# Reworked end of the last layer: final RMS norm sum, gain and rstd scaling, weight-ring ending, and the GpSimd layer loop unrolled

A Trainium2 kernel in raw Bass, reviewed for correctness before it was run.

## The reference

~~~python
import math
import jax, jax.numpy as jnp
from jax import lax
import numpy as np
D_MODEL = 2048
BATCH = 1
SEQ = 256
DEPTH = 2
DEC_BATCH = 8
DEC_SEQ = 4
PAST_LEN = 2048
PAGE_SIZE = 128
MIX_WIDTH = D_MODEL
SWA_WIDTH = MIX_WIDTH // 2
RET_WIDTH = MIX_WIDTH - SWA_WIDTH
SWA_HEADS = 8
SWA_KV_HEADS = 2
SWA_HEAD_DIM = SWA_WIDTH // SWA_HEADS
WINDOW = 128
BLOCK = WINDOW
RET_HEADS = 4
RET_KEY_DIM = RET_WIDTH // RET_HEADS
RET_VAL_DIM = RET_WIDTH // RET_HEADS
RET_CHUNK = 128
ROPE_BASE = 10000.0
N_BUCKETS = 32
MAX_DISTANCE = 128
EPS = 1e-6
_FF_RAW = -(-8 * D_MODEL // 3)
D_FF = -(-_FF_RAW // 256) * 256
_SEG = (SWA_HEADS * SWA_HEAD_DIM, SWA_KV_HEADS * SWA_HEAD_DIM, SWA_KV_HEADS * SWA_HEAD_DIM,
        RET_HEADS * RET_KEY_DIM, RET_HEADS * RET_KEY_DIM, RET_HEADS * RET_VAL_DIM, RET_WIDTH)
IN_COLS = sum(_SEG)
SPLITS = tuple(int(s) for s in np.cumsum(_SEG)[:-1])
kernel_name = "hymba_swa_sink_retention_decode_step"
def _rmsnorm(x, g):
    xf = x.astype(jnp.float32)
    y = xf * lax.rsqrt(jnp.mean(xf * xf, axis=-1, keepdims=True) + EPS)
    return (y * g.astype(jnp.float32)).astype(x.dtype)
def _t5_bucket(dist):
    n = jnp.maximum(dist, 0)
    max_exact = N_BUCKETS // 2
    nf = jnp.maximum(n, 1).astype(jnp.float32)
    large = max_exact + (jnp.log(nf / max_exact) / math.log(MAX_DISTANCE / max_exact)
                         * (N_BUCKETS - max_exact)).astype(jnp.int32)
    large = jnp.minimum(large, N_BUCKETS - 1)
    return jnp.where(n < max_exact, n, large)
def _rotary(x, pos):
    half = x.shape[-1] // 2
    inv = 1.0 / (ROPE_BASE ** jnp.linspace(0.0, 1.0, half, dtype=jnp.float32))
    ang = pos.astype(jnp.float32)[:, None] * inv[None, :]
    cos = jnp.cos(ang)[None, :, None, :]
    sin = jnp.sin(ang)[None, :, None, :]
    xf = x.astype(jnp.float32)
    x1, x2 = xf[..., :half], xf[..., half:]
    return jnp.concatenate([x1 * cos - x2 * sin, x1 * sin + x2 * cos], axis=-1)
def _log_gamma():
    return jnp.log(1.0 - jnp.exp2(-5.0 - jnp.arange(RET_HEADS, dtype=jnp.float32)))
def _project(xn, w_in, pos):
    B, T, _ = xn.shape
    h = jnp.einsum('btd,dc->btc', xn, w_in)
    q_s, k_s, v_s, q_r, k_r, v_r, g_r = jnp.split(h, SPLITS, axis=-1)
    q_s = q_s.reshape(B, T, SWA_HEADS, SWA_HEAD_DIM)
    k_s = k_s.reshape(B, T, SWA_KV_HEADS, SWA_HEAD_DIM)
    v_s = v_s.reshape(B, T, SWA_KV_HEADS, SWA_HEAD_DIM)
    q_r = _rotary(q_r.reshape(B, T, RET_HEADS, RET_KEY_DIM), pos)
    k_r = _rotary(k_r.reshape(B, T, RET_HEADS, RET_KEY_DIM), pos) * (RET_KEY_DIM ** -0.5)
    v_r = v_r.reshape(B, T, RET_HEADS, RET_VAL_DIM).astype(jnp.float32)
    return q_s, k_s, v_s, q_r, k_r, v_r, g_r
def _swa_attend(q, k, v, q_pos, k_pos, sinks, rel_bias):
    B, NB, Q, H, hd = q.shape
    K = k.shape[2]
    G = H // SWA_KV_HEADS
    qg = q.reshape(B, NB, Q, SWA_KV_HEADS, G, hd)
    s = jnp.einsum('bnqkgd,bnjkd->bnkgqj', qg, k).astype(jnp.float32) * (hd ** -0.5)
    delta = q_pos[:, :, None] - k_pos[:, None, :]
    valid = (delta >= 0) & (delta < WINDOW) & (k_pos[:, None, :] >= 0)
    bias = rel_bias.astype(jnp.float32)[_t5_bucket(delta)]
    bias = bias.transpose(0, 3, 1, 2).reshape(NB, SWA_KV_HEADS, G, Q, K)
    s = jnp.where(valid[None, :, None, None], s + bias[None], -1e30)
    sink = sinks.astype(jnp.float32).reshape(SWA_KV_HEADS, G)[None, None, :, :, None, None]
    m = jnp.maximum(jnp.max(s, axis=-1, keepdims=True), sink)
    p = jnp.exp(s - m)
    p = p / (jnp.sum(p, axis=-1, keepdims=True) + jnp.exp(sink - m))
    o = jnp.einsum('bnkgqj,bnjkd->bnqkgd', p.astype(v.dtype), v)
    return o.reshape(B, NB, Q, H * hd)
def _retention_chunk(state, q, k, v):
    C = q.shape[1]
    lg = _log_gamma()
    idx = jnp.arange(C, dtype=jnp.float32)
    diff = idx[:, None] - idx[None, :]
    dmask = jnp.where(diff[None] >= 0, jnp.exp(jnp.maximum(diff, 0.0)[None] * lg[:, None, None]), 0.0)
    s = jnp.einsum('bnhd,bmhd->bhnm', q, k) * dmask[None]
    o = jnp.einsum('bhnm,bmhv->bnhv', s, v)
    q_decay = jnp.exp((idx[:, None] + 1.0) * lg[None, :])
    o = o + jnp.einsum('bnhd,bhdv->bnhv', q, state) * q_decay[None, :, :, None]
    k_decay = jnp.exp((C - 1.0 - idx)[:, None] * lg[None, :])
    new_state = (jnp.exp(C * lg)[None, :, None, None] * state
                 + jnp.einsum('bmhd,bmhv->bhdv', k * k_decay[None, :, :, None], v))
    return new_state, o
def _retention_prompt(q, k, v):
    B, S, H, dk = q.shape
    dv = v.shape[-1]
    nc = S // RET_CHUNK
    def to_chunks(a):
        return a.reshape(B, nc, RET_CHUNK, H, a.shape[-1]).transpose(1, 0, 2, 3, 4)
    s0 = jnp.zeros((B, H, dk, dv), jnp.float32)
    s_fin, o = lax.scan(lambda st, xs: _retention_chunk(st, *xs), s0,
                        (to_chunks(q), to_chunks(k), to_chunks(v)))
    o = o.transpose(1, 0, 2, 3, 4).reshape(B, S, H, dv)
    return o, s_fin
def _mix_out(x, o_swa, o_ret, g_r, w_o):
    B, T = x.shape[:2]
    o_ret = o_ret * lax.rsqrt(jnp.mean(o_ret * o_ret, axis=-1, keepdims=True) + EPS)
    o_ret = o_ret.reshape(B, T, RET_WIDTH) * jax.nn.silu(g_r.astype(jnp.float32))
    cat = jnp.concatenate([o_swa.astype(x.dtype), o_ret.astype(x.dtype)], axis=-1)
    return x + jnp.einsum('btc,cd->btd', cat, w_o)
def _ffn(x, g, w_gate_up, w_down):
    xn = _rmsnorm(x, g)
    a, b = jnp.split(jnp.einsum('btd,df->btf', xn, w_gate_up), 2, axis=-1)
    return x + jnp.einsum('btf,fd->btd', jax.nn.silu(a) * b, w_down)
def setup_inputs(seed: int = 0) -> dict:
    key = jax.random.key(seed)
    ks = jax.random.split(key, 16)
    f32 = jnp.float32
    kv_shape = (DEPTH, DEC_BATCH, WINDOW, SWA_KV_HEADS, SWA_HEAD_DIM)
    return {
        "x_prompt": jax.random.normal(ks[0], (BATCH, SEQ, D_MODEL), f32),
        "x_sample": jax.random.normal(ks[1], (DEC_BATCH, DEC_SEQ, D_MODEL), f32),
        "cache_k_win": jax.random.normal(ks[2], kv_shape, f32),
        "cache_v_win": jax.random.normal(ks[3], kv_shape, f32),
        "state_ret": 0.5 * jax.random.normal(ks[4], (DEPTH, DEC_BATCH, RET_HEADS, RET_KEY_DIM, RET_VAL_DIM), f32),
        "rel_bias": 0.5 * jax.random.normal(ks[5], (N_BUCKETS, SWA_HEADS), f32),
        "w_in": jax.random.normal(ks[6], (DEPTH, D_MODEL, IN_COLS), f32) * D_MODEL ** -0.5,
        "sinks": 0.5 * jax.random.normal(ks[7], (DEPTH, SWA_HEADS), f32),
        "w_o": jax.random.normal(ks[8], (DEPTH, MIX_WIDTH, D_MODEL), f32) * MIX_WIDTH ** -0.5,
        "norm_mix": 1.0 + 0.05 * jax.random.normal(ks[9], (DEPTH, D_MODEL), f32),
        "norm_ffn": 1.0 + 0.05 * jax.random.normal(ks[10], (DEPTH, D_MODEL), f32),
        "w_gate_up": jax.random.normal(ks[11], (DEPTH, D_MODEL, 2 * D_FF), f32) * D_MODEL ** -0.5,
        "w_down": jax.random.normal(ks[12], (DEPTH, D_FF, D_MODEL), f32) * D_FF ** -0.5,
        "norm_final": 1.0 + 0.05 * jax.random.normal(ks[13], (D_MODEL,), f32),
    }
def reference(x_prompt, x_sample, cache_k_win, cache_v_win, state_ret, rel_bias, w_in, sinks,
              w_o, norm_mix, norm_ffn, w_gate_up, w_down, norm_final):
    B, S, _ = x_prompt.shape
    DB, T, _ = x_sample.shape
    nblk = S // BLOCK
    pos_p = jnp.arange(S, dtype=jnp.int32)
    qpos_p = pos_p.reshape(nblk, BLOCK)
    kpos_p = jnp.concatenate([qpos_p - BLOCK, qpos_p], axis=1)
    pos_s = PAST_LEN + jnp.arange(T, dtype=jnp.int32)
    qpos_s = pos_s[None]
    kpos_s = jnp.concatenate([PAST_LEN - WINDOW + jnp.arange(WINDOW, dtype=jnp.int32), pos_s])[None]
    hp, hs = x_prompt, x_sample
    kp_new, vp_new, rp_new, ks_new, vs_new, rs_new = [], [], [], [], [], []
    for l in range(DEPTH):
        xn = _rmsnorm(hp, norm_mix[l])
        q_s, k_s, v_s, q_r, k_r, v_r, g_r = _project(xn, w_in[l], pos_p)
        kb = k_s.reshape(B, nblk, BLOCK, SWA_KV_HEADS, SWA_HEAD_DIM)
        vb = v_s.reshape(B, nblk, BLOCK, SWA_KV_HEADS, SWA_HEAD_DIM)
        k_band = jnp.concatenate([jnp.concatenate([jnp.zeros_like(kb[:, :1]), kb[:, :-1]], axis=1), kb], axis=2)
        v_band = jnp.concatenate([jnp.concatenate([jnp.zeros_like(vb[:, :1]), vb[:, :-1]], axis=1), vb], axis=2)
        o_swa = _swa_attend(q_s.reshape(B, nblk, BLOCK, SWA_HEADS, SWA_HEAD_DIM), k_band, v_band,
                            qpos_p, kpos_p, sinks[l], rel_bias).reshape(B, S, SWA_WIDTH)
        o_ret, st_p = _retention_prompt(q_r, k_r, v_r)
        hp = _mix_out(hp, o_swa, o_ret, g_r, w_o[l])
        hp = _ffn(hp, norm_ffn[l], w_gate_up[l], w_down[l])
        kp_new.append(k_s[:, S - WINDOW:])
        vp_new.append(v_s[:, S - WINDOW:])
        rp_new.append(st_p.astype(x_prompt.dtype))
        xn = _rmsnorm(hs, norm_mix[l])
        q_s, k_s, v_s, q_r, k_r, v_r, g_r = _project(xn, w_in[l], pos_s)
        k_all = jnp.concatenate([cache_k_win[l].astype(k_s.dtype), k_s], axis=1)
        v_all = jnp.concatenate([cache_v_win[l].astype(v_s.dtype), v_s], axis=1)
        o_swa = _swa_attend(q_s[:, None], k_all[:, None], v_all[:, None], qpos_s, kpos_s,
                            sinks[l], rel_bias).reshape(DB, T, SWA_WIDTH)
        st_s, o_ret = _retention_chunk(state_ret[l].astype(jnp.float32), q_r, k_r, v_r)
        hs = _mix_out(hs, o_swa, o_ret, g_r, w_o[l])
        hs = _ffn(hs, norm_ffn[l], w_gate_up[l], w_down[l])
        ks_new.append(k_all[:, -WINDOW:].astype(cache_k_win.dtype))
        vs_new.append(v_all[:, -WINDOW:].astype(cache_v_win.dtype))
        rs_new.append(st_s.astype(state_ret.dtype))
    y_prompt = _rmsnorm(hp, norm_final)
    y_sample = _rmsnorm(hs, norm_final)
    return (y_prompt, y_sample,
            jnp.stack(kp_new), jnp.stack(vp_new), jnp.stack(rp_new),
            jnp.stack(ks_new), jnp.stack(vs_new), jnp.stack(rs_new))
_drawn_inputs = setup_inputs
def setup_inputs(seed=0):
    import zlib
    import numpy as np
    out = dict(_drawn_inputs(seed))
    spreads = {}
    factors = {'sinks': 6.715}
    for name, (base, spread) in spreads.items():
        noise = np.random.default_rng([zlib.crc32(name.encode()), seed]).standard_normal(out[name].shape)
        drawn = base * np.exp(spread * noise) if base else spread * noise
        out[name] = __import__('jax').numpy.asarray(drawn.astype(out[name].dtype))
    for name, factor in factors.items():
        out[name] = (out[name] * factor).astype(out[name].dtype)
    return out
~~~

## The kernel before

This version passed the check below.

Parts that the change does not touch are left out, as marked.

~~~python
from contextlib import ExitStack
import concourse.bass as bass
from concourse import mybir
F32 = mybir.dt.float32
F32R = mybir.dt.float32r
ACT = mybir.ActivationFunctionType
ALU = mybir.AluOpType
AX = mybir.AxisListType
P = 128
D_MODEL = 2048
DEPTH = 2
NP = 256
DB = 8
DT = 4
NS = DB * DT
T = NP + NS
KT = D_MODEL // P
D_FF = 5632
FT = D_FF // P
HEADS = 8
KV = 2
WIN = 128
RH = 4
EPS = 1e-6
SCALE = float(P) ** -0.5
KSCALE = float(256) ** -0.5
PAIR = 2 * P
IN_K, IN_V, IN_QR, IN_KR, IN_VR, IN_GR = 1024, 1280, 1536, 2560, 3584, 4608
COPIES = P // NS
R_IN, R_O, R_FFN, R_DOWN = 0, 22, 30, 74
ROUNDS = 98
P_IN, P_O, P_FFN, P_DOWN = 0, 22, 30, 74
PAIRS_PER_ACC = 41
FULL = (4, 4, 4, 4)
DOWN_ROUNDS = (FULL, FULL, (4, 4, 2, 2))
CREDIT = 2
LEAD = 3
GLEAD = 6
OWN = 4
XLEN = 3 * P
TABLES = {}
# ... lines 42 to 47 left out
TABLE_COLS = _at
FIRST_COLS = TABLES["cos"][0]
BANK_USES = {
# ... lines 51 to 58 left out
BANK_OF = {n: b for uses in BANK_USES.values() for n, b in uses}
# ... lines 60 to 72 left out
def hybrid_trunk(nc, xT, cache_kT, cache_k, cache_v, state, rel_bias, w_in, sinks, sinksT, w_o, gainsT, w_gate_up,
                 w_down, tables, onehot, yT, new_kp, new_vp, new_rp, new_ks, new_vs, new_rs):
    bias_line = nc.dram_tensor("bias_line", (HEADS, XLEN), F32)
    bias_rows = nc.dram_tensor("bias_rows", (HEADS, P, XLEN), F32)
    with ExitStack() as ctx:
        def sb(name, shape, dt=F32):
            return ctx.enter_context(nc.sbuf_tensor(name, shape, dt))
        def sem(name):
            return ctx.enter_context(nc.semaphore(name))
# ... lines 82 to 150 left out
        ps = ctx.enter_context(nc.psum_tensor("ps", [P, 8, 512], F32))
# ... lines 152 to 232 left out
        waited = sem("waited")
        def multiplied(e, r):
            e.wait_ge(ring_used[3], 2 * r + 3)
        def filled(e, name, layer, group=0):
            e.wait_ge(bank_filled[BANK_OF[name]], use_number(name, layer, group) + 1)
        def free(e, name, layer, group=0):
            e.wait_ge(bank_read[BANK_OF[name]], use_number(name, layer, group) + 1)
        def copied(e, name, layer, group=0):
            e.wait_ge(bank_read[BANK_OF[name]], use_number(name, layer, group) + 2)
        def steady(e):
            e.sem_inc(waited, 1)
# ... lines 244 to 248 left out
        def _(sp):
            sp.dma_start(gains[:], gainsT).then_inc(gains_loaded, 16)
            load_x(sp, 0)
            def load_round(r, w, layer, col, kt0=0, sizes=FULL, chunks=4):
                view = w.rearrange("l (t p) n -> p l t n", p=P)
                kt = kt0
# ... lines 255 to 263 left out
                for n, col in enumerate((IN_K, IN_V)):
                    load_round(r0 + n, w_in, layer, col)
                with sp.Fori(0, 4) as i:
                    load_round(r0 + 2 + i, w_in, layer, i * PAIR)
                with sp.Fori(0, RH) as g:
                    for n, col in enumerate((IN_QR, IN_KR, IN_VR, IN_GR)):
                        load_round(r0 + 6 + g * 4 + n, w_in, layer, g * PAIR + col)
                with sp.Fori(0, 8) as i:
                    load_round(r0 + R_O + i, w_o, layer, i * PAIR)
                with sp.Fori(0, FT // 2) as i:
                    load_round(r0 + R_FFN + i * 2, w_gate_up, layer, i * PAIR)
                    load_round(r0 + R_FFN + i * 2 + 1, w_gate_up, layer, i * PAIR + D_FF)
                with sp.Fori(0, 8) as i:
                    for n, sizes in enumerate(DOWN_ROUNDS):
                        load_round(r0 + R_DOWN + i * 3 + n, w_down, layer, i * PAIR, 16 * n, sizes)
            load_round(DEPTH * ROUNDS, w_in, 0, 0, chunks=2)
        @block.scalar
        def _(act):
            def split(r, j0, j1, sizes=FULL):
                for j in range(j0, j1):
                    s, q, n = j // 2, j % 4, sizes[j // 2] // 2
                    act.wait_ge(raw_loaded[s], r * 16 + 16)
                    act.wait_ge(ring_used[q], 2 * r + j // 4 + 1)
                    nc.scalar.activation(w_hi[q][:, 0:n, :], raw[s][:, n * (j % 2):n * (j % 2) + n, :],
                                         ACT.Copy).then_inc(hi_ready[q], 1)
            def split_on(r, lead=LEAD, next_lead=None):
                split(r, lead, 8)
                split(r + 1, 0, next_lead or lead)
            def pair_hi(t, norm):
                steady(act)
                for c in range(2):
                    ins = nc.scalar.activation(xg_hi[:, bass.ds(t + c, 1), :], x_res[:, bass.ds(t + c, 1), :],
                                               ACT.Copy, scale=gains[:, norm, bass.ds(t + c, 1)])
                ins.then_inc(xg_hi_ready, 1)
            def pair_squares(t, n):
                act.wait_ge(sq_added, n + 1)
                steady(act)
                nc.scalar.activation(pair_tmp[:], x_res[:, bass.ds(t, 2), :], ACT.Square).then_inc(sq_ready, 1)
            def residual_pair(t, norm, n):
                pair_hi(t, norm)
                pair_squares(t, n)
            def rms(name, layer):
                filled(act, name, layer)
                nc.scalar.activation(rstd[:], bank(name, T), ACT.Sqrt, bias=eps,
                                     scale=1.0 / D_MODEL).then_inc(bank_read[BANK_OF[name]], 1)
            def copy_out(dst, name, cols, parts=P, c0=0, done=True):
                ins = nc.scalar.activation(dst, bank(name, cols, parts, c0), ACT.Copy)
                if done:
                    ins.then_inc(bank_read[BANK_OF[name]], 1)
                return ins
            nc.scalar.preload_act_table(ACT.Square)
# ... lines 315 to 326 left out
            act.wait_ge(setup_filled, 1)
            nc.scalar.activation(setup_rows[:, 0:XLEN], ps[0:HEADS, 4, 0:XLEN], ACT.Copy).then_inc(bank_read[4], 1)
            nc.scalar.activation(sink_s[:], ps[:, 5, 0:DEPTH], ACT.Copy).then_inc(bank_read[5], 1)
            act.drain().then_inc(rows_ready, 1)
            for layer in range(DEPTH):
# ... lines 332 to 353 left out
                with act.Fori(0, RH) as g:
# ... lines 355 to 377 left out
                    def normalise(h):
# ... lines 379 to 381 left out
                        nc.scalar.activation(probs[h][:, P:P + NP], probs[h][:, P:P + NP], ACT.Copy,
                                             scale=s[:, 1:2]).then_inc(probs_ready, 1)
                    exponentials(0)
                    split(r + 1, 1, 4)
# ... lines 386 to 429 left out
                    for b in range(2):
                        ins = nc.scalar.activation(kr_tok[:, b, :], bank("kr_tok", PAIR, P, PAIR * b), ACT.Copy,
                                                   scale=table("kdecay")[:, bass.ds(g * 2 + b, 1)])
                    ins.then_inc(bank_read[BANK_OF["kr_tok"]], 1)
                    split(r + 3, 2, 3)
                    filled(act, "kr_copies", layer, g)
                    steady(act)
                    nc.scalar.activation(k_stack[:], bank("kr_copies", PAIR), ACT.Copy,
                                         scale=table("kdecay_s")[:, bass.ds(g, 1)]).then_inc(k_hi_ready, 1)
                    split(r + 3, 3, 5)
                    filled(act, "vr_tok", layer, g)
                    copy_out(vr_tok[:], "vr_tok", 512)
                    filled(act, "vr_copies", layer, g)
                    nc.scalar.activation(v_stack[:], bank("vr_copies", PAIR), ACT.Copy).then_inc(v_hi_ready, 1)
                    split(r + 3, 5, 7)
                    def own_keys(b0, b1):
                        for b in range(b0, b1):
                            if b >= OWN:
                                filled(act, f"st{b - OWN}", layer, g)
                            nc.scalar.activation(k_own[:, b % OWN, :], k_stack[:].bitcast(F32), ACT.Copy,
                                                 scale=table("own_rows")[:, b:b + 1]).then_inc(own_ready, 1)
                    act.wait_ge(k_stacked, done + 1)
                    own_keys(0, OWN)
# ... lines 453 to 468 left out
                    nc.scalar.activation(rot_tmp[:, 0, :], bank("gnorm", T), ACT.Sqrt, bias=eps,
                                         scale=1.0 / PAIR).then_inc(bank_read[BANK_OF["gnorm"]], 1)
                    act.wait_ge(gate_raw, done + 1)
                    nc.scalar.activation(gate[:], gate[:], ACT.Silu).then_inc(gate_ready, 1)
# ... lines 473 to 475 left out
                    nc.scalar.activation(cat_hi[:, bass.ds(g * 2 + HEADS, 2), :], vr[:],
                                         ACT.Copy).then_inc(cat_hi_ready, 1)
                split(r0 + R_O, GLEAD, GLEAD + 1)
                with act.Fori(0, 4) as i:
                    for c in range(2):
                        split_on(r0 + R_O + i * 2 + c, GLEAD + 1)
                        n = layer * 16 + i * 2 + c
                        act.wait_ge(x_new, n + 1)
                        pair_squares(i * 4 + 2 * c, n + 8)
                        pair_hi(i * 4 + 2 * c, layer * 2 + 1)
# ... lines 486 to 489 left out
                nc.scalar.preload_act_table(ACT.Silu)
                def gate_up(i, t_hi, first=False):
                    r = r0 + R_FFN + i * 2
                    n = layer * (FT // 2) + i
                    if not first:
                        split_on(r)
                        split(r + 1, LEAD, 4)
                    act.wait_ge(ffn_gate, n + 1)
                    nc.scalar.activation(pair_tmp[:], pair_tmp[:], ACT.Silu).then_inc(ffn_silu, 1)
                    split(r + 1, GLEAD if first else 4, 8)
                    split(r + 2, 0, LEAD)
                    act.wait_ge(hid_ready32, n + 1)
                    steady(act)
                    nc.scalar.activation(t_hi, pair_tmp[:], ACT.Copy).then_inc(hid_hi_ready, 1)
                gate_up(0, cat_hi[:, 0:2, :], first=True)
                with act.Fori(1, KT // 2) as i:
                    gate_up(i, cat_hi[:, bass.ds(i * 2, 2), :])
                with act.Fori(0, (FT - KT) // 2) as i:
                    gate_up(i + KT // 2, hid_hi[:, bass.ds(i * 2, 2), :])
                split(r0 + R_DOWN, LEAD, LEAD + 1)
                with act.Fori(0, 4) as i:
                    for c in range(2):
                        r = r0 + R_DOWN + i * 6 + 3 * c
                        split(r, LEAD + 1, 8)
                        split(r + 1, 0, 8)
                        split(r + 2, 0, 8, DOWN_ROUNDS[2])
                        split(r + 3, 0, LEAD + 1)
                        n = layer * 16 + 8 + i * 2 + c
                        act.wait_ge(x_new, n + 1)
                        pair_squares(i * 4 + 2 * c, n + 8)
                        pair_hi(i * 4 + 2 * c, layer * 2 + 2)
            rms("rms_mix", DEPTH)
            for i in range(4):
                act.wait_ge(y_ready, 4 * i + 4)
                act.dma_start(yT.rearrange("(t p) n -> p t n", p=P)[:, 4 * i:4 * i + 4, :],
                              x_res[:, 4 * i:4 * i + 4, :]).then_inc(out_stored, 16)
            act.wait_ge(out_stored, 64)
        @block.vector
        def _(dve):
            def split(r, j0, j1, sizes=FULL):
                for j in range(j0, j1):
                    s, q, n = j // 2, j % 4, sizes[j // 2] // 2
                    dve.wait_ge(hi_ready[q], 2 * r + j // 4 + 1)
                    nc.vector.tensor_tensor(w_lo[q][:, 0:n, :], raw[s][:, n * (j % 2):n * (j % 2) + n, :],
                                            w_hi[q][:, 0:n, :].bitcast(F32),
                                            ALU.subtract).then_inc(split_ready[q], 1)
            def split_on(r, lead=LEAD, next_lead=None):
                split(r, lead, 8)
                split(r + 1, 0, next_lead or lead)
            def lo_of_pair(t, norm, n):
                dve.wait_ge(xg_hi_ready, n + 1)
                for c in range(2):
                    ins = nc.vector.scalar_tensor_tensor(
# ... lines 543 to 563 left out
            nc.vector.tensor_tensor(setup_squares[:, 3 * KT // 4:, :], x_res[:, 3 * KT // 4:, :],
                                    x_res[:, 3 * KT // 4:, :], ALU.mult).then_inc(sq_ready, KT // 2)
            dve.wait_ge(consts_loaded, 16)
            for layer in range(DEPTH):
# ... lines 568 to 585 left out
                with dve.Fori(0, RH) as g:
                    done = layer * RH + g
                    r = r0 + 6 + g * 4
                    def scores(h):
# ... lines 590 to 596 left out
                        nc.vector.scalar_tensor_tensor(probs[h][:, P:P + NP], bank(f"s{h}", NP, P, P), SCALE,
                                                       biasT[:, h, :], ALU.mult,
                                                       ALU.add).then_inc(bank_read[BANK_OF[f"s{h}"]], 1)
                        dve.drain()
                        nc.vector.tensor_reduce(s[:, 0:1], probs[h][:, 0:P], AX.X, ALU.max)
                        nc.vector.tensor_reduce(s[:, 1:2], probs[h][:, P:P + NP], AX.X, ALU.max)
                        dve.drain()
                        nc.vector.tensor_scalar(s[:, 2:4], s[:, 0:2], s[:, 10:11], -1.0, ALU.max,
                                                ALU.mult).then_inc(negmax_ready, 1)
                    def invert_sum(h):
                        dve.wait_ge(exp_ready, done * 2 + h + 1)
# ... lines 608 to 610 left out
                        nc.vector.reciprocal(s[:, 0:2], s[:, 8:10]).then_inc(sum_inverted, 1)
                    def rotate(x, a, r, scale, r_split):
                        multiplied(dve, r)
                        nc.vector.scalar_tensor_tensor(rot_tmp[:], acc[a], scale, over_pair(cos_std[:]), ALU.mult,
                                                       ALU.mult)
                        nc.vector.scalar_tensor_tensor(pair_tmp[:], acc[a], scale, over_pair(sin_std[:]), ALU.mult,
                                                       ALU.mult).then_inc(acc_read[a], 1)
                        split(r_split, 3, 4)
                        dve.drain()
                        nc.vector.tensor_tensor(x[:, 0, :], rot_tmp[:, 0, :], pair_tmp[:, 1, :], ALU.subtract)
                        nc.vector.tensor_tensor(x[:, 1, :], pair_tmp[:, 0, :], rot_tmp[:, 1, :], ALU.add)
                    def head_lo(h):
                        dve.wait_ge(cat_hi_ready, done * 4 + h + 1)
                        nc.vector.tensor_tensor(cat_lo[:, bass.ds(g + 4 * h, 1), 0:NP], bank(f"pv{h}", NP).unsqueeze(1),
                                                cat_hi[:, bass.ds(g + 4 * h, 1), 0:NP].bitcast(F32),
                                                ALU.subtract).then_inc(bank_read[BANK_OF[f"pv{h}"]], 1)
                    split(r, GLEAD, 7)
                    scores(0)
# ... lines 629 to 655 left out
                    nc.vector.tensor_scalar(samp_p[:], samp_p[:], stats[:, 22:23], None,
                                            ALU.mult).then_inc(samp_probs, 1)
                    split(r + 2, 0, 1)
                    filled(dve, "pT1", layer, g)
# ... lines 660 to 680 left out
                    for h in range(2):
                        where = [x[:, 4 * h:4 * h + 4, bass.ds(g * 2 * DT + NP, 2 * DT)].rearrange(
                            "p h (b t) -> p b h t", b=2) for x in (cat_lo, cat_hi)]
                        ins = nc.vector.tensor_tensor(
                            where[0], samp_heads(h), where[1].bitcast(F32), ALU.subtract)
                    ins.then_inc(bank_read[BANK_OF["samp_oT"]], 1)
                    dve.sem_inc(group_used, 1)
                    split(r + 3, 0, 2)
                    dve.wait_ge(k_hi_ready, done + 1)
                    for p0 in (NS, 3 * NS):
                        ins = nc.vector.scalar_tensor_tensor(
                            k_stack[p0:p0 + NS, :], bank("kr_copies", PAIR, NS, 0, p0),
                            cst[p0:p0 + NS, bass.ds(g + TABLES["kdecay_s"][0], 1)],
                            k_stack[p0:p0 + NS, :].bitcast(F32), ALU.mult, ALU.subtract)
                    ins.then_inc(bank_read[BANK_OF["kr_copies"]], 1)
                    dve.drain().then_inc(k_stacked, 1)
                    split(r + 3, 2, 3)
# ... lines 698 to 709 left out
                    nc.vector.tensor_tensor(inner, inner, table("fold"),
                                            ALU.add).then_inc(bank_read[BANK_OF["ret_s"]], 1)
                    split(r + 3, 3, 5)
                    dve.wait_ge(v_hi_ready, done + 1)
                    nc.vector.scalar_tensor_tensor(state_o[:], bank("vr_copies", PAIR), table("v_rows"), state_o[:],
                                                   ALU.mult, ALU.add).then_inc(o_stacked, 1)
                    nc.vector.tensor_tensor(v_stack[2 * NS:P, :], bank("vr_copies", PAIR, 2 * NS, 0, 2 * NS),
                                            v_stack[2 * NS:P, :].bitcast(F32),
                                            ALU.subtract).then_inc(bank_read[BANK_OF["vr_copies"]], 1)
                    dve.drain().then_inc(v_stacked, 1)
                    split(r + 3, 5, 7)
                    dve.wait_ge(state_loaded, done * 32 + 32)
                    def update_states(b0, b1):
                        for b in range(b0, b1):
                            filled(dve, f"st{b}", layer, g)
                            s = st[:, 2 * b:2 * b + 2, :]
                            ins = nc.vector.scalar_tensor_tensor(
                                s, s, table("gammaC")[:, bass.ds(g, 1)],
                                bank(f"st{b}", 512).rearrange("p (k n) -> p k n", k=2), ALU.mult,
                                ALU.add)
                            ins.then_inc(bank_read[BANK_OF[f"st{b}"]], 1)
                    update_states(0, 1)
                    split(r + 3, 7, 8)
# ... lines 733 to 743 left out
                    copied(dve, "gnorm", layer, g)
                    nc.vector.reciprocal(rot_tmp[:, 0, :], rot_tmp[:, 0, :])
                    dve.drain()
                    for v in range(2):
                        nc.vector.tensor_tensor(vr[:, v, :], bank(f"o{v}", T), rot_tmp[:, 0, :],
                                                ALU.mult).then_inc(bank_read[BANK_OF[f"o{v}"]], 1)
                    split(r + 4, 4, 5)
                    dve.drain()
                    dve.wait_ge(gate_ready, done + 1)
                    nc.vector.tensor_tensor(vr[:], vr[:], gate[:], ALU.mult).then_inc(mixed_ready, 1)
                    split(r + 4, 5, GLEAD)
                    dve.wait_ge(cat_hi_ready, done * 4 + 4)
                    nc.vector.tensor_tensor(cat_lo[:, bass.ds(g * 2 + HEADS, 2), :], vr[:],
                                            cat_hi[:, bass.ds(g * 2 + HEADS, 2), :].bitcast(F32),
                                            ALU.subtract).then_inc(cat_ready, 1)
                def add_to_residual(a, r, i, c):
                    multiplied(dve, r)
                    xs = x_res[:, bass.ds(i * 4 + 2 * c, 2), :]
                    nc.vector.tensor_tensor(xs, acc[a], xs, ALU.add).then_inc(acc_read[a], 1)
                    dve.drain().then_inc(x_new, 1)
                split(r0 + R_O, GLEAD, GLEAD + 1)
                with dve.Fori(0, 4) as i:
                    for c in range(2):
                        split_on(r0 + R_O + i * 2 + c, GLEAD + 1, GLEAD)
                        add_to_residual(c, r0 + R_O + i * 2 + c, i, c)
                        split(r0 + R_O + i * 2 + c + 1, GLEAD, GLEAD + 1)
                        lo_of_pair(i * 4 + 2 * c, layer * 2 + 1, layer * 16 + i * 2 + c + 8)
                split_on(r0 + R_FFN, GLEAD + 1, GLEAD)
                reciprocal_std("rms_ffn", layer)
                def gate_up(i, t_hi, t_lo, first=False):
                    r = r0 + R_FFN + i * 2
                    n = layer * (FT // 2) + i
                    if not first:
                        split_on(r)
                    evacuate(pair_tmp[:], 0, r).then_inc(acc_read[0], 1)
                    dve.drain().then_inc(ffn_gate, 1)
                    split(r + 1, GLEAD if first else 3, 6)
                    dve.wait_ge(ffn_silu, n + 1)
                    nc.vector.tensor_tensor(pair_tmp[:], pair_tmp[:], over_pair(rstd[:]), ALU.mult)
                    split(r + 1, 6, 8)
                    split(r + 2, 0, 3)
                    multiplied(dve, r + 1)
                    nc.vector.tensor_tensor(pair_tmp[:], acc[1], pair_tmp[:], ALU.mult).then_inc(acc_read[1], 1)
                    dve.drain().then_inc(hid_ready32, 1)
                    dve.wait_ge(hid_hi_ready, n + 1)
                    nc.vector.tensor_tensor(t_lo, pair_tmp[:], t_hi.bitcast(F32), ALU.subtract).then_inc(hid_ready, 1)
                gate_up(0, cat_hi[:, 0:2, :], cat_lo[:, 0:2, :], first=True)
                with dve.Fori(1, KT // 2) as i:
                    gate_up(i, cat_hi[:, bass.ds(i * 2, 2), :], cat_lo[:, bass.ds(i * 2, 2), :])
                with dve.Fori(0, (FT - KT) // 2) as i:
                    gate_up(i + KT // 2, hid_hi[:, bass.ds(i * 2, 2), :], hid_lo[:, bass.ds(i * 2, 2), :])
                split(r0 + R_DOWN, LEAD, LEAD + 1)
                with dve.Fori(0, 4) as i:
                    for c in range(2):
                        r = r0 + R_DOWN + i * 6 + 3 * c
                        split(r, LEAD + 1, 8)
                        split(r + 1, 0, 8)
                        split(r + 2, 0, 8, DOWN_ROUNDS[2])
                        split(r + 3, 0, LEAD)
                        add_to_residual(c, r + 2, i, c)
                        split(r + 3, LEAD, LEAD + 1)
                        lo_of_pair(i * 4 + 2 * c, layer * 2 + 2, layer * 16 + 8 + i * 2 + c + 8)
            reciprocal_std("rms_mix", DEPTH)
            for t in range(KT):
                nc.vector.scalar_tensor_tensor(x_res[:, t, :], x_res[:, t, :], gains[:, 2 * DEPTH, t:t + 1],
                                               rstd[:], ALU.mult, ALU.mult).then_inc(y_ready, 1)
        @block.tensor
        def _(pe):
            def products(r, a, x_hi, x_lo, kt0=0, kt_x=0, j0=0, j1=8, sizes=FULL, kts=KT, ready=None):
                for j in range(j0, j1):
                    s, q, n = j // 2, j % 4, sizes[j // 2] // 2
                    k0 = kt0 + sum(sizes[0:s]) + n * (j % 2)
                    if ready is not None:
                        ready(k0, n)
                    pe.wait_ge(split_ready[q], 2 * r + j // 4 + 1 + CREDIT)
                    for t in range(n):
                        k = k0 + t
                        x = k - kt0 + kt_x
                        for c in range(2):
                            cols = slice(P * c, P * c + P)
                            out = acc[a][:, c, :]
# ... lines 825 to 832 left out
            def acc_free(a, layer, pair):
                pe.wait_ge(acc_read[a], layer * PAIRS_PER_ACC + pair + 1)
            def sum_partitions(name, layer, parts, group=0):
                free(pe, name, layer, group)
                for n, x in enumerate(parts):
                    ins = nc.tensor.matmul(bank(name, T), ones, x, start=(n == 0), stop=(n == len(parts) - 1))
                ins.then_inc(bank_filled[BANK_OF[name]], 1)
            for q in range(4):
                pe.sem_inc(ring_used[q], 1)
# ... lines 842 to 847 left out
            nc.tensor.matmul(ps[:, 5, 0:DEPTH], table("head_rows", HEADS), setup_rows[:, XLEN:XLEN + DEPTH],
                             start=True, stop=True).then_inc(setup_filled, 1)
            for layer in range(DEPTH):
                r0 = layer * ROUNDS
                def in_pair(r, a, n, j0=0, j1=8, first=False):
                    def ready(k0, size):
                        pe.wait_ge(xg_ready, layer * 16 + (k0 + size) // 2)
# ... lines 855 to 858 left out
                in_pair(r0 + 1, 1, 0, 0, 2)
                pe.wait_ge(sq_added, layer * 16 + 8 + 1)
                sum_partitions("rms_mix", layer, [sq_acc[:]])
                in_pair(r0 + 1, 1, 0, 2, 6)
                pe.wait_ge(qkv_ready, layer * 6 + 1)
                free(pe, "k_tok", layer)
                for kv in range(KV):
                    nc.tensor.transpose(bank("k_tok", P, P, P * kv), kT[:, kv, P:NP], ident)
                    ins = nc.tensor.transpose(bank("k_tok", P, NS, PAIR + P * kv), kT[:, kv, NP:T], ident)
                ins.then_inc(bank_filled[BANK_OF["k_tok"]], 1)
                in_pair(r0 + 1, 1, 0, 6, 8)
                in_pair(r0 + 2, 0, 1, 0, 4)
                pe.wait_ge(qkv_ready, layer * 6 + 2)
                free(pe, "v_tok", layer)
                for b in range(2):
                    for kv in range(KV):
                        ins = nc.tensor.transpose(bank("v_tok", P, P, PAIR * b + P * kv), vr[:, kv, P * b:P * b + P],
                                                  ident)
                ins.then_inc(bank_filled[BANK_OF["v_tok"]], 1)
                in_pair(r0 + 2, 0, 1, 4, 6)
                free(pe, "v_tok_s", layer)
                for kv in range(KV):
                    ins = nc.tensor.transpose(bank("v_tok_s", P, NS, P * kv), vr[:, kv, NP:T], ident)
                ins.then_inc(bank_filled[BANK_OF["v_tok_s"]], 1)
                in_pair(r0 + 2, 0, 1, 6, 8)
                for n in range(1, 4):
                    in_pair(r0 + 2 + n, n % 2, 1 + n // 2)
                with pe.Fori(0, RH) as g:
# ... lines 887 to 891 left out
                    def is_filled(ins, name):
                        ins.then_inc(bank_filled[BANK_OF[name]], 1)
                    def scores(h):
                        fill(f"s{h}")
# ... lines 896 to 1064 left out
                products(r0 + R_FFN + 1, 1, xg_hi, xg_lo, j1=2)
                pe.wait_ge(sq_added, layer * 16 + 16 + 1)
                sum_partitions("rms_ffn", layer, [sq_acc[:]])
                products(r0 + R_FFN + 1, 1, xg_hi, xg_lo, j0=2)
                with pe.Fori(1, FT // 2) as i:
                    for c in range(2):
                        acc_free(c, layer, i + P_FFN // 2)
                        products(r0 + R_FFN + i * 2 + c, c, xg_hi, xg_lo)
                def hid_wait(k0, size):
                    pe.wait_ge(hid_ready, layer * (FT // 2) + (k0 + size + 1) // 2)
                with pe.Fori(0, 4) as i:
                    for c in range(2):
                        acc_free(c, layer, i + P_DOWN // 2)
                        r = r0 + R_DOWN + i * 6 + 3 * c
                        products(r, c, cat_hi, cat_lo, kts=FT, ready=hid_wait)
                        products(r + 1, c, hid_hi, hid_lo, 16, 0, kts=FT, ready=hid_wait)
                        products(r + 2, c, hid_hi, hid_lo, 32, 16, sizes=DOWN_ROUNDS[2], kts=FT, ready=hid_wait)
                pe.sem_inc(down_done, 1)
            pe.wait_ge(sq_added, DEPTH * 16 + 8 + 1)
            sum_partitions("rms_mix", DEPTH, [sq_acc[:]])
        @block.gpsimd
        def _(pool):
            st_tiles = st[:].rearrange("p (b k) v -> p b k v", b=DB)
            def add_squares(n):
                pool.wait_ge(sq_ready, n + 1)
                nc.gpsimd.tensor_tensor(sq_acc[:], sq_acc[:], pair_tmp[:, 0, :], ALU.add)
                pool.drain()
                nc.gpsimd.tensor_tensor(sq_acc[:], sq_acc[:], pair_tmp[:, 1, :], ALU.add)
                pool.drain().then_inc(sq_added, 1)
            pool.dma_start(setup_hot[:, 0:XLEN], onehot).then_inc(setup_loaded, 16)
            pool.dma_start(setup_hot[0:32, XLEN:XLEN + HEADS], rel_bias).then_inc(setup_loaded, 16)
            with nc.allow_non_contiguous_dma(reason="16 sinks"):
                pool.dma_start(setup_rows[:, XLEN:XLEN + DEPTH], sinksT).then_inc(setup_loaded, 16)
            pool.dma_start(sink_p[:], sinks.rearrange("(o l) h -> o l h", o=1).to_broadcast([P, DEPTH, HEADS])
                           ).then_inc(bias_s_loaded, 16)
# ... lines 1100 to 1102 left out
            for i in range(4):
# ... lines 1104 to 1107 left out
                else:
                    pool.wait_ge(sq_ready, KT // 2)
                pool.drain()
                if i > 0:
# ... lines 1112 to 1115 left out
            nc.gpsimd.tensor_tensor(sq_acc[:], first[:, 0, :], first[:, 1, :], ALU.add)
            pool.drain().then_inc(sq_added, KT // 2)
            pool.wait_ge(rows_ready, 1)
            pool.dma_start(bass.AP(bias_line, 0, [[XLEN, HEADS], [1, XLEN]]), setup_rows[:, 0:XLEN]
# ... lines 1120 to 1124 left out
            def shifted(head, col, dims):
                return bass.AP(bias_rows, head * (P * XLEN) + (P - 1 + col), dims)
            for strip in range(4):
                for b in range(2):
                    rows = slice(32 * strip + 16 * b, 32 * strip + 16 * b + 16)
                    heads = 4 * (strip // 2)
                    pool.dma_start(bias_s[rows, 0:P], shifted(heads, 0, [[P * XLEN, 4], [XLEN - 1, DT], [1, P]])
                                   ).then_inc(bias_s_loaded, 16)
                    pool.dma_start(bias_s[rows, P:P + DT], shifted(heads, P, [[P * XLEN, 4], [XLEN - 1, DT], [1, DT]])
                                   ).then_inc(bias_s_loaded, 16)
            pool.wait_ge(bias_s_loaded, 16 + 16 * 16)
            pool.wait_ge(consts_loaded, 16)
            own = table("own").rearrange("p (n t) -> p n t", t=DT)
            nc.gpsimd.tensor_tensor(own, own, bias_s[:, P:P + DT].unsqueeze(1).to_broadcast([P, 4 * DB, DT]), ALU.add)
            pool.drain()
            with pool.Fori(0, DEPTH) as layer:
                pool.wait_ge(down_done, layer + 1)
                pool.wait_ge(tok_ready, layer * 2 + 1)
                steady(pool)
                rows = new_ks[bass.ds(layer, 1)].rearrange("l b w k d -> (l b) w (k d)")
                vrows = new_vs[bass.ds(layer, 1)].rearrange("l b w k d -> (l b) w (k d)")
                pool.dma_start(new_kp[bass.ds(layer, 1)].rearrange("l o w k d -> (l o w) (k d)"),
                               kp_tok).then_inc(tok_stored, 16)
                for b in range(DB):
                    pool.dma_start(rows[b, WIN - DT:WIN, :], ks_tok[DT * b:DT * b + DT, :]).then_inc(tok_stored, 16)
                pool.wait_ge(tok_ready, layer * 2 + 2)
                steady(pool)
                pool.dma_start(new_vp[bass.ds(layer, 1)].rearrange("l o w k d -> (l o w) (k d)"),
                               v_tok[:, 1, :]).then_inc(tok_stored, 16)
                for b in range(DB):
                    pool.dma_start(vrows[b, WIN - DT:WIN, :], v_tok_s[DT * b:DT * b + DT, :]).then_inc(tok_stored, 16)
                pool.wait_ge(tok_stored, layer * 32 * (1 + DB) + 32 * (1 + DB))
                pool.sem_inc(tok_left, 1)
                def load_group(g):
# ... lines 1159 to 1164 left out
                    pool.dma_start(vc[:], cache_v[bass.ds(layer, 1), bass.ds(g * 2, 2)].rearrange(
                        "l b w k d -> w (l b) (k d)")).then_inc(group_loaded, 16)
                def move_states(g, last=False):
                    done = layer * RH + g
                    def head_rows(states, k):
# ... lines 1170 to 1189 left out
                    pool.wait_ge(state_stored, done * 32 + 32)
                    steady(pool)
                load_group(0)
                with pool.Fori(0, RH - 1) as g:
                    move_states(g)
                move_states(RH - 1, last=True)
                pool.sem_inc(mixer_left, 1)
                for part in range(2):
                    if part == 0:
                        copied(pool, "rms_mix", layer)
                    else:
                        copied(pool, "rms_ffn", layer)
                    steady(pool)
                    nc.gpsimd.memset(sq_acc[:], 0.0)
                    pool.drain()
                    with pool.Fori(0, KT // 2) as i:
                        add_squares(layer * 16 + 8 * part + 8 + i)
                        if part == 0:
                            for w_new, w_old in ((new_ks, cache_k), (new_vs, cache_v)):
                                pool.dma_start(
                                    w_new[bass.ds(layer, 1), bass.ds(i, 1), 0:WIN - DT].rearrange(
                                        "l b w k d -> w (l b) (k d)"),
                                    w_old[bass.ds(layer, 1), bass.ds(i, 1), DT:WIN].rearrange(
                                        "l b w k d -> w (l b) (k d)")).then_inc(window_moved, 16)
            pool.wait_ge(window_moved, DEPTH * DB * 32)
def shape_tables():
    import numpy as np
    f = np.float32
    cst = np.zeros((P, TABLE_COLS), f)
    def put(name, value, parts=P):
        a, b = TABLES[name]
# ... lines 1221 to 1229 left out
    pos = np.concatenate([np.arange(NP), np.tile(2048 + np.arange(DT), DB)]).astype(f)
# ... lines 1231 to 1264 left out
def kernel(x_prompt, x_sample, cache_k_win, cache_v_win, state_ret, rel_bias, w_in, sinks, w_o, norm_mix,
# ... lines 1266 to 1287 left out
    aps = [nc.dram_tensor(k, v.shape, mybir.dt.from_np(v.dtype), kind="ExternalInput").ap() for k, v in ins.items()]
    aps += [nc.dram_tensor(k, shape, F32, kind="ExternalOutput").ap() for k, shape in outs.items()]
# ... lines 1290 to 1295 left out
~~~

## The change

The tail after the last down projection is shortened. ScalarE folds the final norm's gain into `x_res` while the down projection still runs, so VectorE only has to multiply four large blocks by `rstd`. The last pair of row tiles skips GpSimd: its two squares go straight from `pair_tmp` into the TensorE sum, one tile at a time. The dummy weight round that fed the look-ahead splits is dropped, and the GpSimd layer loop becomes a Python loop so that its last trip can be one add shorter.

~~~diff
--- before.py
+++ after.py
@@ -275,9 +275,8 @@
                     load_round(r0 + R_FFN + i * 2 + 1, w_gate_up, layer, i * PAIR + D_FF)
                 with sp.Fori(0, 8) as i:
                     for n, sizes in enumerate(DOWN_ROUNDS):
                         load_round(r0 + R_DOWN + i * 3 + n, w_down, layer, i * PAIR, 16 * n, sizes)
-            load_round(DEPTH * ROUNDS, w_in, 0, 0, chunks=2)
         @block.scalar
         def _(act):
             def split(r, j0, j1, sizes=FULL):
                 for j in range(j0, j1):
@@ -506,22 +505,45 @@
                     gate_up(i, cat_hi[:, bass.ds(i * 2, 2), :])
                 with act.Fori(0, (FT - KT) // 2) as i:
                     gate_up(i + KT // 2, hid_hi[:, bass.ds(i * 2, 2), :])
                 split(r0 + R_DOWN, LEAD, LEAD + 1)
-                with act.Fori(0, 4) as i:
+                last = layer == DEPTH - 1
+                def down_pair(i, c, ends=False):
+                    r = r0 + R_DOWN + i * 6 + 3 * c
+                    t = i * 4 + 2 * c
+                    split(r, LEAD + 1, 8)
+                    split(r + 1, 0, 8)
+                    split(r + 2, 0, 8, DOWN_ROUNDS[2])
+                    if not ends:
+                        split(r + 3, 0, LEAD + 1)
+                    n = layer * 16 + 8 + i * 2 + c
+                    if ends:
+                        act.wait_ge(sq_added, n + 8 + 1)
+                        for k in range(2):
+                            act.wait_ge(x_new, n + 1 + k)
+                            nc.scalar.activation(pair_tmp[:, k, :], x_res[:, t + k, :],
+                                                 ACT.Square).then_inc(sq_ready, 1)
+                    else:
+                        act.wait_ge(x_new, n + 1)
+                        pair_squares(t, n + 8)
+                    if last:
+                        for k in range(2):
+                            ins = nc.scalar.activation(x_res[:, bass.ds(t + k, 1), :], x_res[:, bass.ds(t + k, 1), :],
+                                                       ACT.Copy, scale=gains[:, 2 * DEPTH, bass.ds(t + k, 1)])
+                        ins.then_inc(xg_hi_ready, 1)
+                    else:
+                        pair_hi(t, layer * 2 + 2)
+                if last:
+                    nc.scalar.preload_act_table(ACT.Sqrt)
+                with act.Fori(0, 3 if last else 4) as i:
                     for c in range(2):
-                        r = r0 + R_DOWN + i * 6 + 3 * c
-                        split(r, LEAD + 1, 8)
-                        split(r + 1, 0, 8)
-                        split(r + 2, 0, 8, DOWN_ROUNDS[2])
-                        split(r + 3, 0, LEAD + 1)
-                        n = layer * 16 + 8 + i * 2 + c
-                        act.wait_ge(x_new, n + 1)
-                        pair_squares(i * 4 + 2 * c, n + 8)
-                        pair_hi(i * 4 + 2 * c, layer * 2 + 2)
+                        down_pair(i, c)
+                if last:
+                    down_pair(3, 0)
+                    down_pair(3, 1, ends=True)
             rms("rms_mix", DEPTH)
             for i in range(4):
-                act.wait_ge(y_ready, 4 * i + 4)
+                act.wait_ge(y_ready, i + 1)
                 act.dma_start(yT.rearrange("(t p) n -> p t n", p=P)[:, 4 * i:4 * i + 4, :],
                               x_res[:, 4 * i:4 * i + 4, :]).then_inc(out_stored, 16)
             act.wait_ge(out_stored, 64)
         @block.vector
@@ -755,8 +777,13 @@
                     dve.wait_ge(cat_hi_ready, done * 4 + 4)
                     nc.vector.tensor_tensor(cat_lo[:, bass.ds(g * 2 + HEADS, 2), :], vr[:],
                                             cat_hi[:, bass.ds(g * 2 + HEADS, 2), :].bitcast(F32),
                                             ALU.subtract).then_inc(cat_ready, 1)
+                def add_last_to_residual(a, r, t):
+                    multiplied(dve, r)
+                    for k in range(2):
+                        nc.vector.tensor_tensor(x_res[:, t + k, :], acc[a][:, k, :], x_res[:, t + k, :], ALU.add)
+                        dve.drain().then_inc(x_new, 1)
                 def add_to_residual(a, r, i, c):
                     multiplied(dve, r)
                     xs = x_res[:, bass.ds(i * 4 + 2 * c, 2), :]
                     nc.vector.tensor_tensor(xs, acc[a], xs, ALU.add).then_inc(acc_read[a], 1)
@@ -792,22 +819,34 @@
                     gate_up(i, cat_hi[:, bass.ds(i * 2, 2), :], cat_lo[:, bass.ds(i * 2, 2), :])
                 with dve.Fori(0, (FT - KT) // 2) as i:
                     gate_up(i + KT // 2, hid_hi[:, bass.ds(i * 2, 2), :], hid_lo[:, bass.ds(i * 2, 2), :])
                 split(r0 + R_DOWN, LEAD, LEAD + 1)
-                with dve.Fori(0, 4) as i:
+                last = layer == DEPTH - 1
+                def down_pair(i, c, ends=False):
+                    r = r0 + R_DOWN + i * 6 + 3 * c
+                    split(r, LEAD + 1, 8)
+                    split(r + 1, 0, 8)
+                    split(r + 2, 0, 8, DOWN_ROUNDS[2])
+                    if ends:
+                        add_last_to_residual(c, r + 2, i * 4 + 2 * c)
+                        return
+                    split(r + 3, 0, LEAD)
+                    add_to_residual(c, r + 2, i, c)
+                    split(r + 3, LEAD, LEAD + 1)
+                    if not last:
+                        lo_of_pair(i * 4 + 2 * c, layer * 2 + 2, layer * 16 + 8 + i * 2 + c + 8)
+                with dve.Fori(0, 3 if last else 4) as i:
                     for c in range(2):
-                        r = r0 + R_DOWN + i * 6 + 3 * c
-                        split(r, LEAD + 1, 8)
-                        split(r + 1, 0, 8)
-                        split(r + 2, 0, 8, DOWN_ROUNDS[2])
-                        split(r + 3, 0, LEAD)
-                        add_to_residual(c, r + 2, i, c)
-                        split(r + 3, LEAD, LEAD + 1)
-                        lo_of_pair(i * 4 + 2 * c, layer * 2 + 2, layer * 16 + 8 + i * 2 + c + 8)
+                        down_pair(i, c)
+                if last:
+                    down_pair(3, 0)
+                    down_pair(3, 1, ends=True)
             reciprocal_std("rms_mix", DEPTH)
-            for t in range(KT):
-                nc.vector.scalar_tensor_tensor(x_res[:, t, :], x_res[:, t, :], gains[:, 2 * DEPTH, t:t + 1],
-                                               rstd[:], ALU.mult, ALU.mult).then_inc(y_ready, 1)
+            dve.wait_ge(xg_hi_ready, DEPTH * 16 + 8)
+            for i in range(4):
+                y = x_res[:, 4 * i:4 * i + 4, :]
+                nc.vector.tensor_tensor(y, y, rstd[:].unsqueeze(1).to_broadcast([P, 4, T]),
+                                        ALU.mult).then_inc(y_ready, 1)
         @block.tensor
         def _(pe):
             def products(r, a, x_hi, x_lo, kt0=0, kt_x=0, j0=0, j1=8, sizes=FULL, kts=KT, ready=None):
                 for j in range(j0, j1):
@@ -1079,10 +1118,15 @@
                         products(r, c, cat_hi, cat_lo, kts=FT, ready=hid_wait)
                         products(r + 1, c, hid_hi, hid_lo, 16, 0, kts=FT, ready=hid_wait)
                         products(r + 2, c, hid_hi, hid_lo, 32, 16, sizes=DOWN_ROUNDS[2], kts=FT, ready=hid_wait)
                 pe.sem_inc(down_done, 1)
-            pe.wait_ge(sq_added, DEPTH * 16 + 8 + 1)
-            sum_partitions("rms_mix", DEPTH, [sq_acc[:]])
+            pe.wait_ge(sq_added, DEPTH * 16 + 8)
+            free(pe, "rms_mix", DEPTH)
+            nc.tensor.matmul(bank("rms_mix", T), ones, sq_acc[:], start=True, stop=False)
+            for k in range(2):
+                pe.wait_ge(sq_ready, DEPTH * 16 + 8 + k)
+                ins = nc.tensor.matmul(bank("rms_mix", T), ones, pair_tmp[:, k, :], start=False, stop=(k == 1))
+            ins.then_inc(bank_filled[BANK_OF["rms_mix"]], 1)
         @block.gpsimd
         def _(pool):
             st_tiles = st[:].rearrange("p (b k) v -> p b k v", b=DB)
             def add_squares(n):
@@ -1136,9 +1180,9 @@
             pool.wait_ge(consts_loaded, 16)
             own = table("own").rearrange("p (n t) -> p n t", t=DT)
             nc.gpsimd.tensor_tensor(own, own, bias_s[:, P:P + DT].unsqueeze(1).to_broadcast([P, 4 * DB, DT]), ALU.add)
             pool.drain()
-            with pool.Fori(0, DEPTH) as layer:
+            for layer in range(DEPTH):
                 pool.wait_ge(down_done, layer + 1)
                 pool.wait_ge(tok_ready, layer * 2 + 1)
                 steady(pool)
                 rows = new_ks[bass.ds(layer, 1)].rearrange("l b w k d -> (l b) w (k d)")
@@ -1201,9 +1245,9 @@
                         copied(pool, "rms_ffn", layer)
                     steady(pool)
                     nc.gpsimd.memset(sq_acc[:], 0.0)
                     pool.drain()
-                    with pool.Fori(0, KT // 2) as i:
+                    with pool.Fori(0, KT // 2 - (part == 1 and layer == DEPTH - 1)) as i:
                         add_squares(layer * 16 + 8 * part + 8 + i)
                         if part == 0:
                             for w_new, w_old in ((new_ks, cache_k), (new_vs, cache_v)):
                                 pool.dma_start(
~~~

## The check

The check is the build for the chip, then a run in the instruction-level simulator with its race detector on. The run must end, and the outputs must be finite and agree with the reference within bounds. The ways it can end:

A. it passes
B. a data race: two accesses to the same memory (SBUF, PSUM or DRAM) that nothing orders, a PSUM bank conflict among them
C. a semaphore race: a wait that different increments can meet, or an increment or clear that is not ordered with a wait and can change what the wait sees
D. deadlock or hang: instructions wait on each other for ever, whether the build finds the cycle, the simulator stops, or the run times out
E. NaN or inf turns up in an output or on the way
F. wrong values: finite, but they differ from the reference by more than the check allows
G. a read of memory that was never written or still holds another tile's data, or an access out of bounds
H. the build refuses the kernel: no space, an operand or instruction that the hardware rules do not allow, or a check of the builder such as low-precision accumulation
I. the chip stops the program with an error

## The review, before the run

**Weight ring.** The old ending loaded two chunks of round 196 because both engines split `r + 3` after the last pair. With `ends=True` neither engine splits `r + 3`, so removing `load_round(DEPTH * ROUNDS, ...)` matches.
- `down_pair(3, 0)` has r = r0+92 and still splits j 0..3 of r0+95.
- `down_pair(3, 1)` continues from j = 4 and ends at r0+97, the last of 98 rounds.
- ScalarE issues j = 3 of `r + 3` before it waits on `x_new`, as before, so VectorE's `split(r + 3, LEAD, LEAD + 1)` is fed.
- Layer 0 keeps four trips and its look-ahead into layer 1.
- PE's `CREDIT` cannot come from the dropped splits. Those gave one extra per slot, while the last wait asks for two above the real count.

**`sq_ready` / `sq_added`.**
- Setup gives 8 on each. The existing wait `layer * 16 + 8 + 1` shows one further initial credit on `sq_added`.
- GpSimd now adds pairs n = 8..38, because `KT // 2 - True` is 7 only for part 1 of layer 1. `sq_added` therefore ends at 1+39 = 40.
- PE waits for `DEPTH * 16 + 8` = 40. ScalarE's last pair has n = 31 and waits for n+9 = 40. Both are reachable, and both mean pair 38 has left `pair_tmp`.
- `sq_ready` stands at 39 before the last pair, then goes to 40 and 41. PE waits for 40 and 41, and GpSimd's last wait is 39.

**`x_new`.** There are 31 increments through `down_pair(3, 0)`. `add_last_to_residual` then adds two through drains, and ScalarE waits for 32 and 33. Tile 14 is read while tile 15 is written, so the bytes are disjoint.

**`xg_hi_ready`.** The count is 8 at setup, 16 per layer, one per pair in the new branch, so 40. VectorE waits for `DEPTH * 16 + 8` = 40 before `y = y * rstd`, so every in-place scaling has finished. The skipped `lo_of_pair` fed only a next layer that does not exist.

**In-place scaling of `x_res`.** This deserves the least trust. ScalarE squares a pair and then overwrites it with the gain applied.
- VectorE's residual add on those tiles is ordered before by `x_new`, and its final `y = y * rstd` after by `xg_hi_ready`.
- Square followed by Copy is a read then a write on one in-order engine.
- The new branch has no `steady(act)`, but no wait stands directly before its dynamic operands; the Square does.

**`pair_tmp`.** PE reads column block 0 while ScalarE may write block 1, which is disjoint. Nothing writes `pair_tmp` afterwards.

**PSUM.** The `rms_mix` group is `start=True, stop=False`, then two `start=False` matmuls over the same T = 288 columns, with no other matmul between them. `free` is kept, and `bank_filled` is raised once, on the last matmul. VectorE may be reading `acc[1]` meanwhile, but `rms_mix` was already summed between products into `acc[1]`, so it lies in another bank. The missing `acc_read` increment has no later waiter.

**Output.** `y_ready` now counts 4, and ScalarE waits for i+1 before storing tiles 4i..4i+3. `out_stored` still reaches 64. `rstd` was already read right after `reciprocal_std` before the change.

**GpSimd unroll.** `bass.ds` with integers is already used through `load_group(0)`, and integer-plus-register sums are used on other engines. Part 0 keeps 8 trips, so `window_moved` reaches 2·8·32. The left-out lines see only a constant where a register was.

**Numerics and tables.** (x·g)·rstd in two instructions replaces one instruction with both products, at most a rounding difference. Pairs 32..38 plus the two PE terms cover all 16 tiles once. `gains[:, 2 * DEPTH, ...]` is the row the old code used. Preloading Sqrt changes only when tables load; the Trainium skill's "ScalarE: Activation LUTs" page says a load is placed before any activation that needs one. The operands of the new matmuls are plain F32, like `sq_acc`.

Chances: A 87, B 4, C 2, D 3, E 0.5, F 1.5, G 0.5, H 1.5, I 0.

Forecast: A.

## The result

The version failed with a data race.

~~~text
RaceCondition: Single-core race (core 0)
WRITE(x_res) without proper synchronization with prior op READ(x_res) which is Activation instruction #1960, but this WRITE is only synchronized with Activation instructions through #1958.
Prior Instruction I-3039 : ACT Activation out=[dt.float32@pair_tmp_set:[[576, 128], [1, 576]]] in=[dt.float32@x_res_set:R[Activation_tmp_3037][[4608, 128], [1, 576]], 0, 1, 0] func=ActivationFunctionType.Square  update:S[sq_ready]++1
Current Instruction I-3046 : ACT Activation out=[dt.float32@x_res_set:R[Activation_tmp_3037][[4608, 128], [1, 288]]] in=[dt.float32@x_res_set:R[Activation_tmp_3037][[4608, 128], [1, 288]], 0, dt.float32@gains_set:R[Activation_tmp_3044][[80, 128], [1, 1]], 0] func=ActivationFunctionType.Copy 
~~~

## The repair

A later version passed the same check. Against the failing version:

~~~diff
--- before.py
+++ after.py
@@ -520,18 +520,19 @@
                         act.wait_ge(sq_added, n + 8 + 1)
                         for k in range(2):
                             act.wait_ge(x_new, n + 1 + k)
                             nc.scalar.activation(pair_tmp[:, k, :], x_res[:, t + k, :],
                                                  ACT.Square).then_inc(sq_ready, 1)
                     else:
                         act.wait_ge(x_new, n + 1)
                         pair_squares(t, n + 8)
                     if last:
+                        act.drain()
                         for k in range(2):
                             ins = nc.scalar.activation(x_res[:, bass.ds(t + k, 1), :], x_res[:, bass.ds(t + k, 1), :],
                                                        ACT.Copy, scale=gains[:, 2 * DEPTH, bass.ds(t + k, 1)])
                         ins.then_inc(xg_hi_ready, 1)
                     else:
                         pair_hi(t, layer * 2 + 2)
                 if last:
                     nc.scalar.preload_act_table(ACT.Sqrt)
                 with act.Fori(0, 3 if last else 4) as i:
~~~

## Why

**The fault.** In the last layer, ScalarE reads a pair of `x_res` tiles and then overwrites the same tiles. Nothing between the two makes it wait for the read to finish. In `down_pair` the read is `pair_squares(t, n + 8)`, whose body is `nc.scalar.activation(pair_tmp[:], x_res[:, bass.ds(t, 2), :], ACT.Square)`. The write is the new in-place `ACT.Copy` into `x_res[:, bass.ds(t + k, 1), :]`, scaled by `gains`. Both run on ScalarE, in program order, with no `drain` and no semaphore wait between them.

**How the message arises.** The prior instruction reads `x_res` with 576 elements per partition, which is 2 × 288, the pair read by `pair_squares`. The current instruction reads and writes 288 elements from the same register, `R[Activation_tmp_3037]`. That is the first tile of the pair, so it is the Copy with k = 0. The register-held address places it in the `act.Fori` rather than in `down_pair(3, 0)`, where the tile index is a plain integer. Neither the trip nor the value of `c` is given.

The numbers also fit the code, if #1958 and #1960 count ScalarE's engine instructions.
- Just before its waits, ScalarE runs `split(r + 3, 0, LEAD + 1)`, that is j = 0..3, and then the Square.
- If the Square is #1960, j = 3 is #1959 and j = 2 is #1958.
- VectorE runs `split(r + 3, 0, LEAD)`, j = 0..2, before the add whose drain raises `x_new`.
- ScalarE's wait on `x_new` therefore proves its own work complete through j = 2, #1958, and no further. The Square comes after that wait, so no wait covers it.

This numbering is an inference. The missing order is stated by the message itself.

**Why the old version was clean.** There, ScalarE only read `x_res` at this point: `pair_hi` wrote `xg_hi`. The gain was applied by VectorE after `reciprocal_std("rms_mix", DEPTH)`. That step depends on TensorE's sum, on `sq_added` and on every Square's `sq_ready`, so each Square's read was finished before the overwrite. The reads by `pair_hi` were covered by VectorE's wait on `xg_hi_ready` in `lo_of_pair`. The change moved the overwrite ahead of that chain.

**The repair.** It adds one line, `act.drain()`, under `if last:` and before the two Copies. The drain holds ScalarE until the Square has completed, so the write is truly ordered after the read. This is a cure and not a silencing. It stands after both branches, so it also covers `down_pair(3, 1, ends=True)`, where the two one-tile Squares precede the same Copies. One drain serves both Copies, since they touch different tiles.

The repaired version passes with no other difference. The shorter weight ring, the new counts on `sq_added`, `sq_ready`, `x_new` and `y_ready`, the three-part `rms_mix` sum and the unrolled GpSimd loop are therefore not at fault under this check.

**Not settled.** Whether other pairs would have been reported had the run gone on is not run. Whether the values came out right in the failing order is also not shown, and neither is the time the drain costs.

## On a chip

Nothing shown measures a ScalarE write that follows a ScalarE read of the same bytes, so harm on a chip is not settled. The Trainium skill's "ScalarE: Activation LUTs" page says back-to-back ACTIVATEs overlap by about 93 ns, so completion of the Square before the Copy starts is not guaranteed; but both stream from the same first tile, with the Square ahead, and the queue is in order, so the Copy may never overtake it. If it did, the Square would see gain-scaled values and `rstd` would be wrong.

## The review in hindsight

The review named the right place, "In-place scaling of `x_res`. This deserves the least trust", and then closed it with "Square followed by Copy is a read then a write on one in-order engine." That step took issue order for completion order without checking what ScalarE waits on between the two lines.

The code printed before the run argued against it. The kernel puts drains between dependent instructions of one engine: `dve.drain()` before the `tensor_reduce` pair in `scores`, and `pool.drain()` between the two adds of `add_squares`. Those are reads after writes, but they show that at those places this kernel does not lean on queue order.

The review also noticed that "The new branch has no `steady(act)`" and considered only the dynamic operands. Listing the waits between the Square in `pair_squares` and the Copy would have given an empty list: `x_new` and `sq_added` are both waited on before it. The semaphore counts were right, and the later passing run bears them out. B was given 4.

## What to carry to other kernels

When a change turns a read-only use of a buffer into an in-place update, or moves the overwrite to the engine that reads it, look for the wait that proves the earlier read complete. Program order on one engine did not satisfy this race detector; a drain between the read and the write did. Also ask which semaphore chain ordered the overwrite at its old place, and whether the new place still lies behind it.
